# A change to a kernel

A Trainium2 kernel in Tile for eight cores. Each change is traced through the code before it is run; then its result is given, and at the end why.

## The inputs

From the reference program:

~~~python
D_MODEL = 1024
BATCH = 1
SEQ = 512
DEPTH = 1
CHUNK = 64
HEAD_DIM = 64
H_SB = 8
H_CH = 8
W_SB = H_SB * HEAD_DIM
W_CH = H_CH * HEAD_DIM
MIX_WIDTH = W_SB + W_CH
LOOKBACK = 8
BAND = (LOOKBACK + 1) * CHUNK
REL_CLIP = 128
Q_BLOCK = 128
D_FF = 2816
PLE_DIM = 256
EPS = 1e-6
NEG_INF = -1e30
kernel_name = "hybrid_stickbreak_chunkattn_macaron_block"
_drawn_inputs = setup_float32
def setup_float32(seed: int = 0) -> dict:
    key = jax.random.key(0)
    ks = jax.random.split(key, 24)
    f32 = jnp.float32
    def w(k, shape, fan_in):
        return jax.random.normal(k, shape, f32) * (fan_in ** -0.5)
    def gain(k, n):
        return 1.0 + 0.05 * jax.random.normal(k, (DEPTH, n), f32)
    return {
        "x": jax.random.normal(ks[0], (BATCH, SEQ, D_MODEL), f32),
        "p": jax.random.normal(ks[1], (DEPTH, BATCH, SEQ, PLE_DIM), f32),
        "g_ffn1_pre": gain(ks[2], D_MODEL),
        "g_ffn1_post": gain(ks[3], D_MODEL),
        "w_ffn1_gate": w(ks[4], (DEPTH, D_MODEL, D_FF), D_MODEL),
        "w_ffn1_up": w(ks[5], (DEPTH, D_MODEL, D_FF), D_MODEL),
        "w_ffn1_down": w(ks[6], (DEPTH, D_FF, D_MODEL), D_FF),
        "g_mix_pre": gain(ks[7], D_MODEL),
        "g_mix_post": gain(ks[8], D_MODEL),
        "w_in": w(ks[9], (DEPTH, D_MODEL, 3 * MIX_WIDTH), D_MODEL),
        "g_out_sb": gain(ks[10], W_SB),
        "g_out_ch": gain(ks[11], W_CH),
        "rel_bias": 0.02 * jax.random.normal(ks[12], (DEPTH, H_CH, 2 * REL_CLIP + 1), f32),
        "w_out": w(ks[13], (DEPTH, MIX_WIDTH, D_MODEL), MIX_WIDTH),
        "g_ffn2_pre": gain(ks[14], D_MODEL),
        "g_ffn2_post": gain(ks[15], D_MODEL),
        "w_ffn2_gate": w(ks[16], (DEPTH, D_MODEL, D_FF), D_MODEL),
        "w_ffn2_up": w(ks[17], (DEPTH, D_MODEL, D_FF), D_MODEL),
        "w_ffn2_down": w(ks[18], (DEPTH, D_FF, D_MODEL), D_FF),
        "w_ple_proj": w(ks[19], (DEPTH, PLE_DIM, D_MODEL), PLE_DIM),
        "w_ple_gate": w(ks[20], (DEPTH, D_MODEL, D_MODEL), D_MODEL),
        "g_ple_post": gain(ks[21], D_MODEL),
    }
def setup_float32(seed=0):
    import zlib
    import numpy as np
    out = dict(_drawn_inputs(seed))
    spreads = {}
    factors = {'rel_bias': 8.0, 'g_ffn2_pre': 2.837, 'g_ffn2_post': 4.064, 'g_ple_post': 2.999}
    for name, (base, spread) in spreads.items():
        noise = np.random.default_rng([zlib.crc32(name.encode()), seed]).standard_normal(out[name].shape)
        drawn = base * np.exp(spread * noise) if base else spread * noise
        out[name] = __import__('jax').numpy.asarray(drawn.astype(out[name].dtype))
    for name, factor in factors.items():
        out[name] = (out[name] * factor).astype(out[name].dtype)
    return out
def setup_inputs():
    return {k: jnp.asarray(v).astype(jnp.bfloat16) for k, v in setup_float32(0).items()}
~~~

## The kernel

This version passes the check below.

~~~python
import numpy as np
import ml_dtypes
import concourse.bass as bass
from concourse import mybir
BF = mybir.dt.bfloat16
F32 = mybir.dt.float32
A = mybir.ActivationFunctionType
OP = mybir.AluOpType
AX = mybir.AxisListType
ET = mybir.EngineType
ALL8 = ("core_a", "core_b", "hbm")
GROUPS = [list(range(8))]
EPS = 1e-6
NEG = -1e30
def input_shard_spec():
    return {
        "w_ffn1_gate": (None, None, ALL8),
        "w_ffn1_up": (None, None, ALL8),
        "w_ffn1_down": (None, ALL8, None),
        "w_ffn2_gate": (None, None, ALL8),
        "w_ffn2_up": (None, None, ALL8),
        "w_ffn2_down": (None, ALL8, None),
        "rel_bias": (None, ALL8, None),
    }
def _consts():
    p = np.arange(128)
    ident = (p[:, None] == p[None, :]).astype(np.float32)
    sel = np.zeros((128, 2, 32), np.float32)
    for m in range(2):
        for q in range(128):
            sel[q, m, m * 16 + q % 16] = 1.0
    negl = -(p[:, None] >= p[None, :]).astype(np.float32)
    negones = -np.ones((128, 128), np.float32)
    maskneg = np.where(p[:, None] >= p[None, :], NEG, 0.0).astype(np.float32)
    anti = ident[:, ::-1].copy()
    blk2 = (p[:, None] // 64 == np.arange(2)[None, :]).astype(np.float32) / 512.0
    onehot = (p[:, None] == p[None, :] // 32).astype(np.float32)
    late = np.concatenate([sel.reshape(128, 64), negl, negones, maskneg, anti, blk2, onehot], axis=1)
    quad = (p[:, None] % 32 == p[None, :] % 32).astype(np.float32) / 1024.0
    return ident.astype(ml_dtypes.bfloat16), late.astype(ml_dtypes.bfloat16), quad
def kernel(tc, ins, outs):
    nc = tc.nc
    early_np, late_np, quad_np = _consts()
    early_d = nc.inline_tensor(early_np, name="kearly")
    late_d = nc.inline_tensor(late_np, name="klate")
    quad_d = nc.inline_tensor(quad_np, name="kquad")
    brow_d = nc.dram_tensor("bias_row", [1, 640], BF, kind="Internal")
    x = ins["x"][0]
    PE = nc.tensor
    DV = nc.vector
    AC = nc.scalar
    GP = nc.gpsimd
    SP = nc.sync
    def mm(out, lhsT, rhs, start, stop, free=False):
        return PE.matmul(out, lhsT=lhsT, rhs=rhs, start=start, stop=stop, skip_group_check=free)
    with tc.sbuf_pool(name="sb", bufs=1) as sb, tc.sbuf_pool(name="wk", bufs=2) as wk, \
            tc.psum_pool(name="ps", bufs=8) as ps, \
            tc.manual_schedule(engines={ET.PE, ET.Activation, ET.DVE, ET.Pool}):
        def bank(shape=(128, 512), dt=F32):
            return ps.tile(list(shape), dt, name="bank", tag="bank")
        def gate_on(dma, inst):
            tc.add_manual_dep(
                dma.ins, inst.ins.name,
                mybir.DependencyInfo(mybir.DependencyClass.Sync, mybir.DependencyReason.DATA),
                reason="weights after",
            )
        recv = {f: [sb.tile([128, 1024], BF, name=f"recv{f}{m}") for m in range(4)] for f in (1, 2)}
        ua = {f: [[sb.tile([128, 8, 4, 32], BF, name=f"ua{f}{T}{kh}") for kh in range(2)] for T in range(2)] for f in (1, 2)}
        oa = [sb.tile([128, 8, 32], BF, name=f"oa{T}") for T in range(2)]
        og_ = [sb.tile([128, 8, 256], BF, name=f"oall{T}") for T in range(2)]
        shared = [t[:] for f in (1, 2) for t in recv[f]] + [t[:] for f in (1, 2) for l in ua[f] for t in l]
        shared += [t[:] for t in oa] + [t[:] for t in og_]
        dz = sb.tile([128, 512], BF, name="dz")
        DV.memset(dz[:], 0.0)
        tiny = sb.tile([1, 2], F32, name="tiny")
        DV.memset(tiny[:], 0.0)
        mhalf = sb.tile([128, 2], F32, name="mhalf")
        DV.memset(mhalf[:], -0.5)
        brow = sb.tile([1, 640], BF, name="brow")
        DV.memset(brow[:], 0.0)
        def warm(n):
            b = bank()
            for _ in range(n):
                mm(b[:], dz[:, 0:128], dz[:], True, True)
        def table(func):
            AC.activation(tiny[:, 1:2], tiny[:, 0:1], func)
        xt = [sb.tile([128, 1024], BF, name=f"xt{j}") for j in range(4)]
        xperm = x.rearrange("(H s m a) d -> H m s a d", H=2, s=8, m=2, a=16)
        w1g = sb.tile([128, 8, 352], BF, name="w1g", tag="wgate")
        w1u = sb.tile([128, 8, 352], BF, name="w1u", tag="wup")
        gv = ins["w_ffn1_gate"][0].rearrange("(k p) f -> p k f", p=128)
        uv = ins["w_ffn1_up"][0].rearrange("(k p) f -> p k f", p=128)
        early = sb.tile([128, 128], BF, name="early")
        late = sb.tile([128, 706], BF, name="late")
        gst = sb.tile([8, 128], BF, name="gst")
        gst2 = sb.tile([32, 128], BF, name="gst2")
        def grow(q, dst, n, w):
            return q.dma_start(out=dst, in_=ins[n][0].rearrange("(k p) -> k p", p=w))
        SP.dma_start(out=xt[0][:], in_=xperm[0, 0])
        AC.dma_start(out=early[:], in_=early_d[:, :])
        grow(GP, gst[:], "g_ffn1_pre", 128)
        SP.dma_start(out=xt[1][:], in_=xperm[0, 1])
        table(A.Silu)
        AC.dma_start(out=w1g[:, 0:4, :], in_=gv[:, 0:4, :])
        SP.dma_start(out=w1u[:, 0:4, :], in_=uv[:, 0:4, :])
        for j in (2, 3):
            SP.dma_start(out=xt[j][:], in_=xperm[1, j - 2])
        SP.dma_start(out=w1g[:, 4:8, :], in_=gv[:, 4:8, :])
        SP.dma_start(out=w1u[:, 4:8, :], in_=uv[:, 4:8, :])
        ident = early[:, 0:128]
        sel = late[:, 0:64].rearrange("p (m t) -> p m t", m=2)
        negl = late[:, 64:192]
        negones = late[:, 192:320]
        maskneg = late[:, 320:448]
        anti = late[:, 448:576]
        blk2 = late[:, 576:578]
        onehot = late[0:4, 578:706]
        wd = {f: sb.tile([128, 3, 1024], BF, name=f"w{f}d") for f in (1, 2)}
        def load_down(f, after=None):
            w = ins[f"w_ffn{f}_down"][0]
            ds = [SP.dma_start(out=wd[f][:, 0:2, :], in_=w[0:256, :].rearrange("(k p) d -> p k d", p=128)),
                  SP.dma_start(out=wd[f][0:96, 2, :], in_=w[256:352, :])]
            if after is not None:
                for d in ds:
                    gate_on(d, after)
        load_down(1)
        SP.dma_start(out=late[:], in_=late_d[:, :])
        quad = sb.tile([128, 128], F32, name="quad")
        SP.dma_start(out=quad[:], in_=quad_d[:, :])
        gpost = {}
        pid = SP.partition_id()
        xrow = sb.tile([64, 1024], BF, name="xrow")
        for T in range(2):
            SP.dma_start(out=xrow[32 * T:32 * T + 32, :], in_=x[bass.ds(pid * 32 + 256 * T, 32), :])
        GPOST = ("g_ffn1_post", "g_mix_post", "g_ffn2_post", "g_ple_post")
        grow4 = sb.tile([4, 4, 256], BF, name="grow4")
        for i, n in enumerate(GPOST):
            SP.dma_start(out=grow4[:, i, :], in_=ins[n][0].rearrange("(q c) -> q c", q=4))
        xo = [sb.tile([128, 256], BF, name=f"xo{T}") for T in range(2)]
        gp4 = sb.tile([128, 4, 256], BF, name="gp4")
        gpost = {n: gp4[:, i, :] for i, n in enumerate(GPOST)}
        win = sb.tile([128, 8, 6, 64], BF, name="win")
        wiv = ins["w_in"][0].rearrange("(k p) (b c) -> p k b c", p=128, b=6)
        for b, dst in enumerate((0, 2, 4, 1, 3, 5)):
            SP.dma_start(out=win[:, :, dst, :], in_=wiv[:, :, b, bass.ds(pid * 64, 64)])
        rbrow = sb.tile([1, 257], BF, name="rbrow")
        SP.dma_start(out=rbrow[:], in_=ins["rel_bias"][0])
        winf = win[:].rearrange("p k b d -> p k (b d)")
        ptok = sb.tile([64, 256], BF, name="ptok")
        for T in range(2):
            SP.dma_start(out=ptok[32 * T:32 * T + 32, :], in_=ins["p"][0, 0][bass.ds(pid * 32 + 256 * T, 32), :])
        wo = sb.tile([128, 8, 1024], BF, name="wo")
        wov = ins["w_out"][0].rearrange("(h r d) n -> h d r n", h=2, r=8)
        def load_wo(rh, after):
            for h in range(2):
                gate_on(SP.dma_start(out=wo[64 * h:64 * h + 64, 4 * rh:4 * rh + 4, :], in_=wov[h, :, 4 * rh:4 * rh + 4, :]), after)
        gT = sb.tile([128, 40], F32, name="gT")
        xT = sb.tile([128, 8, 512], BF, name="xT")
        warm(9)
        gps = bank((128, 8), BF)
        PE.transpose(gps[:], gst[:], ident[0:8, 0:8])
        def rs_pow(e, name, n=1):
            r = wk.tile([128, n], F32, name=name)
            GP.tensor_tensor(r[:], e, mhalf[:, 0:n], OP.pow)
            return r
        def stat_tile(j):
            sa = wk.tile([128, 1], F32, name=f"xsa{j}")
            sc = wk.tile([128, 1], F32, name=f"xsc{j}")
            ja = wk.tile([128, 512], BF, name="xja")
            jc = wk.tile([128, 512], BF, name="xjc")
            AC.activation(ja[:], xt[j][:, 0:512], A.Square, accum_out=sa[:])
            DV.scalar_tensor_tensor(jc[:], xt[j][:, 512:1024], 1.0, xt[j][:, 512:1024], OP.mult, OP.mult, accum_out=sc[:])
            e = wk.tile([128, 1], F32, name=f"xe{j}")
            DV.tensor_scalar(e[:], sa[:], sc[:], 1024 * EPS, OP.add, OP.add)
            return rs_pow(e[:], f"xr{j}")
        def diag_tile(j, r):
            dg = wk.tile([128, 128], BF, name=f"xdg{j}")
            DV.tensor_scalar(dg[:], ident, r[:], 32.0, OP.mult, OP.mult)
            return dg
        def turn_tile(j, dg):
            dst = xT[:, :, 128 * j:128 * j + 128]
            for hh in range(2):
                tp = bank((128, 4, 128))
                for k in range(4):
                    kk = 4 * hh + k
                    mm(tp[:, k, :], xt[j][:, 128 * kk:128 * kk + 128], dg[:], True, True)
                if hh == 0:
                    DV.tensor_tensor(dst[:, 0:4, :], tp[:], gT[:, 0:4].unsqueeze(2).to_broadcast([128, 4, 128]), OP.mult)
                else:
                    for k in range(4):
                        AC.activation(dst[:, 4 + k, :], tp[:, k, :], A.Copy, scale=gT[:, 4 + k:5 + k])
        rs = [stat_tile(j) for j in range(2)]
        dgs = [diag_tile(j, rs[j]) for j in range(2)]
        DV.tensor_copy(gT[:, 0:8], gps[:])
        for j in range(2):
            turn_tile(j, dgs[j])
        rs += [stat_tile(j) for j in (2, 3)]
        dgs += [diag_tile(j, rs[j]) for j in (2, 3)]
        for i, n in enumerate(("g_mix_pre", "g_ffn2_pre")):
            grow(GP, gst2[8 * i:8 * i + 8, :], n, 128)
        grow(GP, gst2[16:24, 0:64], "g_out_sb", 64)
        grow(GP, gst2[16:24, 64:128], "g_out_ch", 64)
        grow(GP, gst2[24:32, :], "g_ffn2_post", 128)
        MT = ((0, 128), (128, 128), (256, 96))
        hid = {f: sb.tile([128, 3, 512], BF, name=f"hid{f}", tag="hid") for f in (1, 2)}
        part = [sb.tile([128, 1024], BF, name=f"part{m}", tag=f"part{m}") for m in range(4)]
        gate = {}
        with tc.collective(replica_groups=GROUPS, shared_outs=shared, sems=24) as cc:
            sems = iter(cc.sems)
            def send(dst, src, **pat):
                s = next(sems)
                inc = cc.remote_dma_broadcast_einops(dst, src, remote_sem=s, **pat)
                return s, inc
            def land(token, dst):
                cc.wait_inc(token[0], token[1], acquire=[dst])
            def ffn_up(f, T, rhs_of, wg, wu, mid=None):
                bs = [bank() for _ in MT]
                def evac(m):
                    cn = MT[m][1]
                    s = wk.tile([128, 256], BF, name="silu")
                    AC.activation(s[0:cn, :], bs[m][0:cn, 0:256], A.Silu)
                    dst, a, b = hid[f][0:cn, m, 256 * T:256 * T + 256], s[0:cn, :], bs[m][0:cn, 256:512]
                    if f == 2:
                        dst = dst.rearrange("p (mm s a) -> p s mm a", mm=2, s=8)
                        a, b = (z.rearrange("p (s mm a) -> p s mm a", mm=2, s=8) for z in (a, b))
                    DV.tensor_tensor(dst, a, b, OP.mult)
                order = [(k, m) for k in range(4) for m in range(3)] + [(k, m) for m in range(3) for k in range(4, 8)]
                for n, (k, m) in enumerate(order):
                    c0, cn = MT[m]
                    for g, w in enumerate((wg, wu)):
                        i = mm(bs[m][0:cn, 256 * g:256 * g + 256], w[:, k, c0:c0 + cn], rhs_of(k),
                               k == 0 and g == 0, k == 7, free=True)
                        gate.setdefault((f, T, n // 3), i)
                    if k == 7:
                        evac(m)
                    if (n + 1) / 3 in (mid or {}):
                        for fn in mid[(n + 1) / 3]:
                            fn()
            def ffn_down(f, m, split, mid=None):
                bks = [bank(), bank()]
                def part_mm(h, ks):
                    for k in ks:
                        c0, cn = MT[k]
                        i = mm(bks[h][:], hid[f][0:cn, k, 128 * m:128 * m + 128], wd[f][0:cn, k, 512 * h:512 * h + 512],
                               k == 0, k == 2)
                        gate.setdefault((f, "down", m), i)
                fresh = m % 2 == 0
                if fresh:
                    part_mm(0, (0, 1))
                    part_mm(1, (0, 1))
                for h in range(2):
                    b = bks[h]
                    part_mm(h, (2,) if fresh else (0, 1, 2))
                    c = slice(512 * h, 512 * h + 512)
                    if h == 0:
                        DV.tensor_copy(part[m][:, c], b[:])
                    else:
                        AC.activation(part[m][:, c], b[:], A.Copy)
                    for fn in (mid or {}).get(h, ()):
                        fn()
                    if split or h == 1:
                        c = c if split else slice(0, 1024)
                        land(send(recv[f][m][:, c], part[m][:, c], rearrange="R (S a) c -> S (R a) c"), recv[f][m][:, c])
            def sumsq(src, name, scale=1.0, out=None):
                s = out if out is not None else wk.tile([128, 1], F32, name=name)[:]
                junk = wk.tile([128, 256], BF, name="rjunk")
                AC.activation(junk[:], src, A.Square, scale=scale, accum_out=s)
                return s
            def fold(f, T, cb):
                for j in range(2):
                    for q in range(4):
                        mm(cb[32 * q:32 * q + 32, 0:256], sel[:, j, :], recv[f][2 * T + j][:, 256 * q:256 * q + 256],
                           j == 0, j == 1, free=True)
            def chain(T, src, gp, resid, nm, weight, ssx, hold, first=None):
                if first is not None:
                    first()
                n = 1 if ssx is None else 4
                st = wk.tile([128, 4], F32, name="st4")
                if ssx is not None:
                    DV.tensor_scalar(st[:, 3:4], ssx, 256 * EPS, None, OP.add)
                sumsq(src, "", 1.0 / weight, out=st[:, 0:1])
                t = wk.tile([128, 256], F32, name="pn_t")
                DV.tensor_tensor(t[:], src, gp, OP.mult)
                if ssx is not None:
                    sumsq(t[:], "", out=st[:, 1:2])
                    junk2 = wk.tile([128, 256], BF, name="rjunk3")
                    DV.scalar_tensor_tensor(junk2[:], t[:], 2.0, resid, OP.mult, OP.mult, accum_out=st[:, 2:3])
                yield
                kb = bank((128, 8))
                mm(kb[:, 0:n], quad[:], st[:, 0:n], True, True, free=True)
                e = wk.tile([128, 1], F32, name="ne")
                DV.tensor_scalar(e[:], kb[:, 0:1], EPS / weight ** 2, None, OP.add)
                r = rs_pow(e[:], "nr")
                h = sb.tile([128, 256], BF, name=f"{nm}{T}")
                hold["h"] = h
                if ssx is None:
                    DV.scalar_tensor_tensor(h[:], t[:], r[:], resid, OP.mult, OP.add)
                    return
                s3 = wk.tile([128, 3], F32, name="s3")
                DV.tensor_copy(s3[:], kb[:, 1:4])
                r2 = wk.tile([128, 1], F32, name="r2")
                DV.reciprocal(r2[:], e[:])
                d3 = wk.tile([128, 1], F32, name="d3")
                DV.tensor_scalar(d3[:], s3[:, 0:1], r2[:], s3[:, 2:3], OP.mult, OP.add)
                yield
                q = wk.tile([128, 1], F32, name="q2")
                DV.tensor_scalar(q[:], s3[:, 1:2], r[:], d3[:], OP.mult, OP.add)
                rr = rs_pow(q[:], "nr2")
                DV.scalar_tensor_tensor(h[:], t[:], r[:], resid, OP.mult, OP.add)
                hold["r"] = rr
                yield
            def turn_h(h, d, cb):
                for j in range(2):
                    mm(cb[:, 256 + 128 * j:384 + 128 * j], h[:, 128 * j:128 * j + 128], d, True, True, free=True)
                return cb[:, 256:512].rearrange("p (j q t) -> p q j t", j=2, q=4)
            def diag(hold):
                hold["d"] = wk.tile([128, 128], BF, name="diag")
                DV.tensor_scalar(hold["d"][:], ident, hold["r"][:], None, OP.mult)
            def gather(f, T, hold, g0):
                pT = turn_h(hold["h"], hold["d"][:], hold["cb"])
                u = sb.tile([128, 4, 2, 32], BF, name=f"u{f}{T}")
                g = gT[:, g0:g0 + 8].rearrange("p (q j) -> p q j", q=4).unsqueeze(3)
                for kh in range(2):
                    qs = slice(2 * kh, 2 * kh + 2)
                    DV.tensor_tensor(u[:, qs], pT[:, qs], g[:, qs].to_broadcast([128, 2, 2, 32]), OP.mult)
                    land(send(ua[f][T][kh][:].rearrange("p r k t -> p r (k t)"),
                              u[:, qs].rearrange("p q j t -> p (q j t)"), repeat="R p f -> S p R f"), ua[f][T][kh][:])
            def hsq(h, name):
                s = sb.tile([128, 1], F32, name=name)
                return sumsq(h[:], "", out=s[:])
            qT = sb.tile([128, 512], BF, name="qT")
            kT = sb.tile([128, 512], BF, name="kT")
            v = sb.tile([128, 4, 128], BF, name="v")
            def qkv(T):
                qb, kb, vb = bank((128, 256)), bank((128, 256)), bank((128, 256))
                c = slice(256 * T, 256 * T + 256)
                def qk(kh):
                    for k in range(4 * kh, 4 * kh + 4):
                        rhs = ua[1][T][kh][:, :, k % 4, :]
                        i = mm(qb[:], winf[:, k, 0:128], rhs, k == 0, k == 7)
                        gate.setdefault(("qkv", T, kh), i)
                        mm(kb[:], winf[:, k, 128:256], rhs, k == 0, k == 7)
                def vv(kh):
                    for k in range(4 * kh, 4 * kh + 4):
                        for r in range(8):
                            p0 = 32 * (r % 4)
                            c0 = 128 * (r // 4)
                            mm(vb[p0:p0 + 32, c0:c0 + 128], ua[1][T][kh][:, r, k % 4, :], winf[:, k, 256:384],
                               k == 0 and r < 4, k == 7, free=True)
                qk(0)
                vv(0)
                yield
                qk(1)
                yield
                AC.activation(qT[:, c], qb[:], A.Copy, scale=0.125)
                DV.tensor_copy(kT[:, c], kb[:])
                yield
                vv(1)
                yield
                DV.tensor_copy(v[:, 2 * T:2 * T + 2, :].rearrange("p a b -> p (a b)"), vb[:])
            btile = sb.tile([128, 512], BF, name="btile")
            class Attention:
                def __init__(self, T):
                    self.T, self.nkt = T, 2 * T + 2
                    self.lo, self.hi = 256 * T, 256 * T + 256
                    self.q0 = {kt: max(self.lo, 128 * kt) for kt in range(self.nkt)}
                    self.qts = (2 * T + 1, 2 * T)
                    self.nmax, self.es, self.P, self.dg, self.pb, self.ptT = {}, {}, {}, {}, {}, {}
                def zreg(self, kt, a=None):
                    a = self.q0[kt] if a is None else a
                    o = 256 * (kt % 2)
                    return self.zb[kt // 2][:, o + a - self.q0[kt]:o + self.hi - self.q0[kt]]
                def sreg(self, t, kt):
                    o = 256 * kt
                    return t[:, o:o + self.hi - self.q0[kt]]
                def width(self, b):
                    return 384 if b == self.T else 512
                def z(self):
                    self.z_sb()
                    self.z_ch()
                def z_sb(self):
                    T, nkt = self.T, self.nkt
                    self.zb = [bank() for _ in range(T + 1)]
                    for kt in reversed(range(nkt)):
                        mm(self.zreg(kt), kT[0:64, 128 * kt:128 * kt + 128], qT[0:64, self.q0[kt]:self.hi],
                           kt % 2 == 1, False, free=True)
                        if kt >= 2 * T:
                            mm(self.zreg(kt)[:, 0:128], ident, maskneg, False, True, free=True)
                def z_ch(self):
                    T, qts = self.T, self.qts
                    if T == 0:
                        c = bank()
                        self.creg = {1: c[:, 0:256], 0: c[:, 256:384]}
                    else:
                        self.creg = {qt: bank()[:, 0:128 * qt + 128] for qt in qts}
                    for qt in qts:
                        mm(self.creg[qt], qT[64:128, 128 * qt:128 * qt + 128], kT[64:128, 0:128 * qt + 128],
                           T == 1 or qt == 1, False, free=True)
                def bias(self):
                    for qt in self.qts:
                        mm(self.creg[qt], anti, btile[:, 128 * (3 - qt):512], False, True, free=True)
                def softplus(self):
                    T = self.T
                    self.sp = sb.tile([128, 512 * (T + 1)], BF, name=f"sp{T}")
                    for b in reversed(range(T + 1)):
                        w = self.width(b)
                        AC.activation(self.sp[:, 512 * b:512 * b + w], self.zb[b][:, 0:w], A.Softplus)
                def rowmax(self, qt):
                    self.nmax[qt] = wk.tile([128, 1], F32, name=f"nmax{qt}")
                    DV.tensor_reduce(self.nmax[qt][:], self.creg[qt], AX.X, OP.max, negate=True)
                def cumsum(self):
                    for kt in reversed(range(self.nkt)):
                        mm(self.zreg(kt), negl, self.sreg(self.sp, kt), False, True, free=True)
                        for kp in range(kt + 1, self.nkt):
                            mm(self.zreg(kt, self.q0[kp]), negones, self.sreg(self.sp, kp), False, True, free=True)
                def exps(self):
                    self.exp_ch()
                    self.exp_sb()
                def exp_ch(self):
                    for qt in self.qts:
                        self.P[qt] = sb.tile([128, 128 * qt + 128], BF, name=f"P{qt}")
                        self.es[qt] = wk.tile([128, 1], F32, name=f"esum{qt}")
                        AC.activation(self.P[qt][:], self.creg[qt], A.Exp, bias=self.nmax[qt][:], accum_out=self.es[qt][:])
                def exp_sb(self):
                    T = self.T
                    self.at = sb.tile([128, 512 * (T + 1)], BF, name=f"at{T}")
                    for b in range(T + 1):
                        w = self.width(b)
                        AC.activation(self.at[:, 512 * b:512 * b + w], self.zb[b][:, 0:w], A.Exp)
                def recip(self, qt):
                    ri = wk.tile([128, 1], F32, name=f"erec{qt}")
                    DV.reciprocal(ri[:], self.es[qt][:])
                    self.dg[qt] = wk.tile([128, 128], BF, name=f"edg{qt}")
                    DV.tensor_scalar(self.dg[qt][:], ident, ri[:], None, OP.mult)
                def pt(self, qt):
                    self.pb[qt] = bank()
                    for kt in range(qt + 1):
                        c = slice(128 * kt, 128 * kt + 128)
                        mm(self.pb[qt][:, c], self.P[qt][:, c], self.dg[qt][:], True, True, free=True)
                def pt_evac(self, qt):
                    w = 128 * qt + 128
                    self.ptT[qt] = sb.tile([128, w], BF, name=f"ptT{qt}")
                    DV.tensor_copy(self.ptT[qt][:], self.pb[qt][:, 0:w])
                def pv(self):
                    T, nkt = self.T, self.nkt
                    ob = bank((128, 256))
                    for kt in range(nkt):
                        mm(ob[0:64, self.q0[kt] - self.lo:256], v[:, kt, 0:64], self.sreg(self.at, kt), kt == 0, kt == nkt - 1,
                           free=True)
                    n = 0
                    for qt in self.qts:
                        for kt in range(qt + 1):
                            c = 128 * qt - self.lo
                            mm(ob[64:128, c:c + 128], v[:, kt, 64:128], self.ptT[qt][:, 128 * kt:128 * kt + 128],
                               n == 0, kt == qt, free=True)
                            n += 1
                    osb = sb.tile([128, 256], BF, name=f"osb{T}")
                    DV.tensor_copy(osb[:], ob[:])
                    land(send(oa[T][:], osb[:].rearrange("p (s t) -> p s t", s=8), rearrange="R p S t -> S p R t"), oa[T][:])
            def w_out(T, hold):
                sq = sb.tile([128, 8, 32], BF, name=f"osq{T}")
                AC.activation(sq[:], oa[T][:], A.Square)
                og = sb.tile([128, 8, 32], BF, name=f"og{T}")
                DV.tensor_tensor(og[:], oa[T][:], gT[:, 24:32].unsqueeze(2).to_broadcast([128, 8, 32]), OP.mult)
                ssr = sb.tile([128, 32], BF, name=f"ssr{T}")
                with nc.allow_low_precision("eight squares, averaged over 512"):
                    DV.tensor_reduce(ssr[:], sq[:].rearrange("p r t -> p t r"), AX.X, OP.add)
                cb = bank()
                Fs = (cb, bank())
                stb = bank((128, 8))
                for r in range(8):
                    for q in range(4):
                        for e in range(2):
                            i = mm(Fs[e][32 * q:32 * q + 32, 0:256], og[64 * e:64 * e + 64, r, :],
                               wo[64 * e:64 * e + 64, r, 256 * q:256 * q + 256], r == 0, r == 7, free=True)
                    gate.setdefault(f"wo{T}", i)
                    if r == 1:
                        for q in range(4):
                            mm(stb[32 * q:32 * q + 32, 0:2], ssr[:], blk2, True, True, free=True)
                        e2 = wk.tile([128, 2], F32, name="one")
                        DV.tensor_scalar(e2[:], stb[:, 0:2], EPS, None, OP.add)
                        ors = rs_pow(e2[:], "onr", n=2)
                fb = wk.tile([128, 256], F32, name="fb")
                AC.activation(fb[:], Fs[1][:, 0:256], A.Copy, scale=ors[:, 1:2])
                f2 = wk.tile([128, 256], F32, name="f2")
                DV.scalar_tensor_tensor(f2[:], cb[:, 0:256], ors[:, 0:1], fb[:], OP.mult, OP.add)
                hold["f"], hold["cb"] = f2, cb
            H1 = [{}, {}]
            H2 = [{}, {}]
            H3 = [{}, {}]
            S = {}
            def adv(g):
                return lambda: next(g, None)
            xss = [None, None]
            def chain1(T):
                cb = bank()
                H1[T]["cb"] = cb
                return chain(T, cb[:, 0:256], gpost["g_ffn1_post"], xo[T][:], "h1", 0.5, xss[T], H1[T],
                             first=lambda: fold(1, T, cb))
            def late_chain(make):
                box = []
                def step():
                    if not box:
                        box.append(make())
                    next(box[0], None)
                return step
            def setup():
                gps2 = bank((128, 32), BF)
                PE.transpose(gps2[:], gst2[:], ident[0:32, 0:32])
                DV.tensor_copy(gT[:, 8:40], gps2[:])
                DV.tensor_scalar(brow[:, 0:384], brow[:, 0:384], rbrow[:, 256:257], None, OP.add)
                rv = rbrow[:, 1:256]
                DV.tensor_copy(brow[:, 384:639], bass.AP(rv.tensor, rv.offset + 254, [rv.ap[0], [-1, 255]]))
                xb = bank()
                for T in range(2):
                    for q in range(4):
                        mm(xb[32 * q:32 * q + 32, 256 * T:256 * T + 256], ident[0:64, 32 * T:32 * T + 32],
                           xrow[:, 256 * q:256 * q + 256], True, True, free=True)
                for T in range(2):
                    AC.activation(xo[T][:], xb[:, 256 * T:256 * T + 256], A.Copy)
                for i in range(2):
                    gb = bank()
                    mm(gb[:], onehot, grow4[:, 2 * i:2 * i + 2, :].rearrange("p a b -> p (a b)"), True, True)
                    DV.tensor_copy(gp4[:, 2 * i:2 * i + 2, :].rearrange("p a b -> p (a b)"), gb[:])
                for T in range(2):
                    xss[T] = hsq(xo[T], f"xoss{T}")
            ffn_up(1, 0, lambda k: xT[:, k, 0:256], w1g, w1u,
                   {5: [lambda: turn_tile(2, dgs[2])], 6: [lambda: turn_tile(3, dgs[3])]})
            for m in (0, 1):
                ffn_down(1, m, False)
            c1A = late_chain(lambda: chain1(0))
            ffn_up(1, 1, lambda k: xT[:, k, 256:512], w1g, w1u,
                   {1: [setup], 7 / 3: [c1A], 11 / 3: [c1A], 13 / 3: [c1A], 16 / 3: [lambda: diag(H1[0])],
                    18 / 3: [lambda: gather(1, 0, H1[0], 8)]})
            SP.dma_start(out=brow_d[:, :], in_=brow[:])
            SP.dma_start(out=btile[:], in_=bass.AP(brow_d, 0, [[1, 128], [1, 512]]))
            load_wo(0, gate[(1, 1, 0)])
            ffn_down(1, 2, False)
            ffn_down(1, 3, True)
            table(A.Softplus)
            DV.memset(btile[64:128, 448:512], NEG)
            qkvA = qkv(0)
            next(qkvA)
            next(qkvA)
            next(qkvA)
            c1B = late_chain(lambda: chain1(1))
            c1B()
            next(qkvA)
            load_wo(1, gate[("qkv", 0, 0)])
            attA = Attention(0)
            attA.z_sb()
            c1B()
            attA.softplus()
            attA.z_ch()
            attA.bias()
            attA.rowmax(1)
            c1B()
            attA.rowmax(0)
            attA.cumsum()
            diag(H1[1])
            attA.exps()
            warm(3)
            gather(1, 1, H1[1], 8)
            attA.recip(1)
            attA.recip(0)
            next(qkvA, None)
            warm(2)
            attA.pt(1)
            attA.pt_evac(1)
            attA.pt(0)
            attA.pt_evac(0)
            warm(1)
            attA.pv()
            h1ss = [hsq(H1[T]["h"], f"h1ss{T}") for T in range(2)]
            table(A.Softplus)
            qkvB = qkv(1)
            next(qkvB)
            w_out(0, H2[0])
            next(qkvB)
            w2g = sb.tile([128, 8, 352], BF, name="w2g", tag="wgate")
            w2u = sb.tile([128, 8, 352], BF, name="w2u", tag="wup")
            gate_on(SP.dma_start(out=w2g[:], in_=ins["w_ffn2_gate"][0].rearrange("(k p) f -> p k f", p=128)), gate[("qkv", 1, 0)])
            gate_on(SP.dma_start(out=w2u[:], in_=ins["w_ffn2_up"][0].rearrange("(k p) f -> p k f", p=128)), gate[("qkv", 1, 0)])
            def chain2(T):
                return chain(T, H2[T]["f"][:], gpost["g_mix_post"], H1[T]["h"][:], "h2", 1.0, h1ss[T], H2[T])
            c2A = chain2(0)
            attB = Attention(1)
            next(c2A)
            next(qkvB)
            next(qkvB)
            next(c2A)
            attB.z_sb()
            next(c2A)
            attB.softplus()
            attB.z_ch()
            attB.bias()
            diag(H2[0])
            gather(2, 0, H2[0], 16)
            attB.rowmax(3)
            attB.cumsum()
            attB.rowmax(2)
            attB.exps()
            attB.recip(3)
            warm(2)
            attB.pt(3)
            attB.recip(2)
            attB.pt_evac(3)
            next(qkvB, None)
            table(A.Silu)
            def pt_B():
                attB.pt(2)
                attB.pt_evac(2)
            def wout_B():
                w_out(1, H2[1])
                S["c2B"] = chain2(1)
                next(S["c2B"])
            def step2B():
                next(S["c2B"])
            ffn_up(2, 0, lambda k: ua[2][0][k // 4][:, :, k % 4, :], w2g, w2u,
                   {2 / 3: [pt_B], 5 / 3: [attB.pv], 11 / 3: [wout_B], 15 / 3: [step2B], 17 / 3: [step2B],
                    20 / 3: [lambda: diag(H2[1])], 22 / 3: [lambda: gather(2, 1, H2[1], 16)]})
            load_down(2, gate[(2, 0, 2)])
            ffn_down(2, 0, False)
            ffn_down(2, 1, False)
            wp = sb.tile([128, 2, 1024], BF, name="wp")
            wg = sb.tile([128, 8, 1024], BF, name="wg")
            gate_on(SP.dma_start(out=wp[:], in_=ins["w_ple_proj"][0].rearrange("(k p) n -> p k n", p=128)), gate["wo1"])
            for h in range(4):
                gate_on(SP.dma_start(
                    out=wg[:, 2 * h:2 * h + 2, :],
                    in_=ins["w_ple_gate"][0, 256 * h:256 * h + 256, :].rearrange("(k p) n -> p k n", p=128)), gate["wo1"])
            ppT = bank((128, 2, 64), BF)
            for k in range(2):
                PE.transpose(ppT[:, k, :], ptok[:, 128 * k:128 * k + 128], ident[0:64, 0:64])
            pTs = sb.tile([128, 2, 64], BF, name="pTs")
            DV.tensor_copy(pTs[:], ppT[:])
            proj = sb.tile([128, 512], F32, name="proj")
            def ple_proj():
                pb = bank()
                for T in range(2):
                    for k in range(2):
                        for q in range(4):
                            mm(pb[32 * q:32 * q + 32, 256 * T:256 * T + 256], pTs[:, k, 32 * T:32 * T + 32],
                               wp[:, k, 256 * q:256 * q + 256], T == 0 and k == 0, k == 1, free=True)
                AC.activation(proj[:], pb[:], A.Copy)
            def chain3(T):
                cb = bank()
                H3[T]["cb"] = cb
                return chain(T, cb[:, 0:256], gpost["g_ffn2_post"], H2[T]["h"][:], "h3", 0.5, None, H3[T],
                             first=lambda: fold(2, T, cb))
            def gate_mm(gt, lhs, ks):
                for k in ks:
                    for q in range(4):
                        mm(gt[32 * q:32 * q + 32, :], lhs[:, k, :], wg[:, k, 256 * q:256 * q + 256], k == 0, k == 7, free=True)
            def ple_norm_in(T, gate_in):
                th = wk.tile([128, 256], F32, name="th")
                AC.activation(th[:], gate_in, A.Tanh, scale=0.5)
                e = wk.tile([128, 256], F32, name="e")
                DV.scalar_tensor_tensor(e[:], th[:], 1.0, proj[:, 256 * T:256 * T + 256], OP.add, OP.mult)
                ss = sumsq(e[:], "ess")
                t = wk.tile([128, 256], F32, name="et")
                DV.tensor_tensor(t[:], e[:], gpost["g_ple_post"], OP.mult)
                return ss, t
            def ple_norm_out(T, ss, t, h3):
                rbk = bank((128, 8))
                mm(rbk[:, 0:1], quad[:], ss, True, True, free=True)
                ee = wk.tile([128, 1], F32, name="ne")
                DV.tensor_scalar(ee[:], rbk[:, 0:1], 4 * EPS, None, OP.add)
                r = rs_pow(ee[:], "nr")
                o = sb.tile([128, 256], BF, name=f"o{T}")
                DV.scalar_tensor_tensor(o[:], t[:], r[:], h3[:], OP.mult, OP.add)
                ov = outs[0][0, 256 * T:256 * T + 256, :].rearrange("(r t) (q c) -> q t r c", r=8, q=4)
                for qq in range(2):
                    p = slice(64 * qq, 64 * qq + 64)
                    land(send(og_[T][p], o[p, :], repeat="R p f -> S p R f"), og_[T][p])
                for q in range(4):
                    eng = AC if T == 1 and q % 2 else SP
                    eng.dma_start(out=ov[q], in_=og_[T][32 * q:32 * q + 32])
            def ple_first():
                cb = H3[0]["cb"]
                h3 = H3[0]["h"]
                pT = turn_h(h3, ident, cb)
                h3T = sb.tile([128, 8, 32], BF, name="h3T0")
                DV.tensor_copy(h3T[:].rearrange("p (q j) t -> p q j t", q=4), pT)
                yield
                gt = bank((128, 256))
                gate_mm(gt, h3T, range(8))
                ss, t = ple_norm_in(0, gt[:])
                yield
                ple_norm_out(0, ss, t, h3)
            def ple_resid():
                hb = bank()
                pT = turn_h(H2[1]["h"], ident, hb)
                h2T = sb.tile([128, 8, 32], BF, name="h2T")
                DV.tensor_copy(h2T[:].rearrange("p (q j) t -> p q j t", q=4), pT)
                yield
                gt = bank((128, 256))
                gate_mm(gt, h2T, range(8))
                AC.activation(hg[:], gt[:], A.Copy)
            def fold_T(fb, j, kh):
                for k in range(4 * kh, 4 * kh + 4):
                    mm(fb[:, k, :], recv[2][2 + j][:, 128 * k:128 * k + 128], sel[:, j, :], j == 0 and k == 0, j == 1, free=True)
            def ple_last(hg):
                cb = bank((128, 256))
                fb = bank((128, 8, 32))
                tT = sb.tile([128, 8, 32], BF, name="tT")
                gc = gT[:, 32:40].unsqueeze(2)
                def fold_j(j, qs):
                    for q in qs:
                        mm(cb[32 * q:32 * q + 32, :], sel[:, j, :], recv[2][2 + j][:, 256 * q:256 * q + 256],
                           j == 0, j == 1, free=True)
                fold_T(fb, 0, 0)
                fold_T(fb, 0, 1)
                fold_j(0, range(4))
                fold_T(fb, 1, 0)
                fold_j(1, (0, 1))
                fold_T(fb, 1, 1)
                fold_j(1, (2, 3))
                ss = sumsq(cb[:], "rss", 2.0)
                gt = bank((128, 256))
                for kh in range(2):
                    ks = slice(4 * kh, 4 * kh + 4)
                    DV.tensor_tensor(tT[:, ks, :], fb[:, ks, :], gc[:, ks].to_broadcast([128, 4, 32]), OP.mult)
                gate_mm(gt, tT, range(4))
                kb = bank((128, 8))
                mm(kb[:, 0:1], quad[:], ss, True, True, free=True)
                gate_mm(gt, tT, range(4, 8))
                e = wk.tile([128, 1], F32, name="ne")
                DV.tensor_scalar(e[:], kb[:, 0:1], 4 * EPS, None, OP.add)
                r = rs_pow(e[:], "nr")
                t = wk.tile([128, 256], F32, name="pn_t")
                DV.tensor_tensor(t[:], cb[:], gpost["g_ffn2_post"], OP.mult)
                lg = sb.tile([128, 256], F32, name="lg")
                DV.scalar_tensor_tensor(lg[:], gt[:], r[:], hg[:], OP.mult, OP.add)
                h3 = sb.tile([128, 256], BF, name="h31")
                DV.scalar_tensor_tensor(h3[:], t[:], r[:], H2[1]["h"][:], OP.mult, OP.add)
                ss2, t2 = ple_norm_in(1, lg[:])
                ple_norm_out(1, ss2, t2, h3)
            hg = sb.tile([128, 256], F32, name="hg")
            pR = late_chain(ple_resid)
            c3A = late_chain(lambda: chain3(0))
            pA = late_chain(ple_first)
            ffn_up(2, 1, lambda k: ua[2][1][k // 4][:, :, k % 4, :], w2g, w2u,
                   {2: [ple_proj], 3: [pR], 4: [c3A], 5: [c3A], 7: [pA], 8: [pA]})
            ffn_down(2, 2, False)
            ffn_down(2, 3, True)
            pR()
            pA()
            ple_last(hg)
~~~

## The check

Each version is built for the chip and then run in the instruction-level simulator with its race detector on. The run must end, and the outputs must be finite and agree with the reference within bounds. A version can fail by a data race, a semaphore race, a deadlock, NaN or inf, wrong values, a read of memory that it has not written, or a refusal by the build. The simulator fills memory that was never written with NaN and refuses most reads of bytes that still belong to an earlier tile. Tile gives a tile its slot at its first write; tiles of one tag take their slots in the order in which the code first writes them, while other ready work may be reordered; a deadlock over slots is found when the kernel is built.

## Change 1, to the kernel above

~~~diff
--- before.py
+++ after.py
@@ -348,12 +348,13 @@
                             mm(vb[p0:p0 + 32, c0:c0 + 128], ua[1][T][kh][:, r, k % 4, :], winf[:, k, 256:384],
                                k == 0 and r < 4, k == 7, free=True)
                 qk(0)
-                vv(0)
                 yield
                 qk(1)
                 yield
                 AC.activation(qT[:, c], qb[:], A.Copy, scale=0.125)
                 DV.tensor_copy(kT[:, c], kb[:])
+                yield
+                vv(0)
                 yield
                 vv(1)
                 yield
@@ -530,8 +531,8 @@
                 ffn_down(1, m, False)
             c1A = late_chain(lambda: chain1(0))
             ffn_up(1, 1, lambda k: xT[:, k, 256:512], w1g, w1u,
-                   {1: [setup], 7 / 3: [c1A], 11 / 3: [c1A], 13 / 3: [c1A], 16 / 3: [lambda: diag(H1[0])],
-                    18 / 3: [lambda: gather(1, 0, H1[0], 8)]})
+                   {1: [setup], 7 / 3: [c1A], 13 / 3: [c1A], 15 / 3: [c1A], 18 / 3: [lambda: diag(H1[0])],
+                    20 / 3: [lambda: gather(1, 0, H1[0], 8)]})
             SP.dma_start(out=brow_d[:, :], in_=brow[:])
             SP.dma_start(out=btile[:], in_=bass.AP(brow_d, 0, [[1, 128], [1, 512]]))
             load_wo(0, gate[(1, 1, 0)])
@@ -544,18 +545,19 @@
             next(qkvA)
             next(qkvA)
             c1B = late_chain(lambda: chain1(1))
+            next(qkvA)
             c1B()
             next(qkvA)
             load_wo(1, gate[("qkv", 0, 0)])
             attA = Attention(0)
             attA.z_sb()
+            attA.z_ch()
             c1B()
             attA.softplus()
-            attA.z_ch()
             attA.bias()
             attA.rowmax(1)
+            attA.rowmax(0)
             c1B()
-            attA.rowmax(0)
             attA.cumsum()
             diag(H1[1])
             attA.exps()
@@ -601,7 +603,7 @@
             attB.rowmax(2)
             attB.exps()
             attB.recip(3)
-            warm(2)
+            next(qkvB)
             attB.pt(3)
             attB.recip(2)
             attB.pt_evac(3)
@@ -625,10 +627,11 @@
             wp = sb.tile([128, 2, 1024], BF, name="wp")
             wg = sb.tile([128, 8, 1024], BF, name="wg")
             gate_on(SP.dma_start(out=wp[:], in_=ins["w_ple_proj"][0].rearrange("(k p) n -> p k n", p=128)), gate["wo1"])
-            for h in range(4):
+            def load_wg(h, after):
                 gate_on(SP.dma_start(
                     out=wg[:, 2 * h:2 * h + 2, :],
-                    in_=ins["w_ple_gate"][0, 256 * h:256 * h + 256, :].rearrange("(k p) n -> p k n", p=128)), gate["wo1"])
+                    in_=ins["w_ple_gate"][0, 256 * h:256 * h + 256, :].rearrange("(k p) n -> p k n", p=128)), after)
+            load_wg(0, gate["wo1"])
             ppT = bank((128, 2, 64), BF)
             for k in range(2):
                 PE.transpose(ppT[:, k, :], ptok[:, 128 * k:128 * k + 128], ident[0:64, 0:64])
@@ -741,7 +744,7 @@
             c3A = late_chain(lambda: chain3(0))
             pA = late_chain(ple_first)
             ffn_up(2, 1, lambda k: ua[2][1][k // 4][:, :, k % 4, :], w2g, w2u,
-                   {2: [ple_proj], 3: [pR], 4: [c3A], 5: [c3A], 7: [pA], 8: [pA]})
+                   {1 / 3: [lambda: [load_wg(h, gate[(2, 1, 0)]) for h in (1, 2, 3)]], 2: [ple_proj], 3: [pR], 4: [c3A], 5: [c3A], 7: [pA], 8: [pA]})
             ffn_down(2, 2, False)
             ffn_down(2, 3, True)
             pR()
~~~

### Trace

1. The hunks, in order.
 - `qkv`: `vv(0)` moves from the first stage to its own stage after the qT/kT evacuation. The generator gains one yield, and bank `vb` gets a later first write.
 - `ffn_up(1, 1, ...)`: the mid keys for `c1A`, `diag` and `gather` move to 7/3, 13/3, 15/3, 18/3 and 20/3. This touches the bank `cb` and `wk` tiles such as `st4`, `ne` and `diag`.
 - First attention: one extra `next(qkvA)`, `z_ch` ahead of the second `c1B`, and `rowmax(0)` ahead of the third.
 - Second attention: `warm(2)` becomes `next(qkvB)`.
 - `wg`: slices 1 to 3 are loaded inside `ffn_up(2, 1)`, gated on `gate[(2, 1, 0)]` instead of `gate["wo1"]`.

2. Do the generator stages still line up? They are now qk(0) | qk(1) | evacuation | vv(0) | vv(1) | copy to `v`. For qkvA, three `next` calls reach the evacuation, the added one runs vv(0), the one after `c1B()` runs vv(1), and `next(qkvA, None)` copies. `attA.pv()` follows that copy.
 For qkvB, one call precedes `w_out` and one follows it, and two between the `c2A` calls give the evacuation and vv(0). The replacement call gives vv(1), and `next(qkvB, None)` copies `v[:, 2:4]`. `attB.pv` runs later, at 5/3 of `ffn_up(2, 0)`. No call raises StopIteration, and every v slice is written before it is read.

3. Does splitting `vb` disturb its accumulation? In vv(0) at k=0, r=0..3 start with `k == 0 and r < 4` at partitions 0, 32, 64 and 96, columns 0..127. Each clears only its own quadrant of the bank, as the Trainium skill's PSUM page states.
 r=4..7 then write columns 128..255 without start, find clear bits and overwrite. vv(1) has k=4..7, start False, so it adds. The work now lying between the two is in other live banks, whose clears cannot reach `vb`. The sums are the same.

4. Are `qT` and `kT` ready when needed? `z_sb` and `z_ch` follow the third stage in both halves. `gate[("qkv", T, 0)]` is set by the first matmul of `qk(0)`, so `load_wo(1, ...)` and the w2 loads find their key.

5. The mid keys: n runs 0..23 and the test is `(n + 1) / 3 in mid`. 7/3 is n=6, 13/3 n=12, 15/3 equals 5.0 at n=14, 18/3 equals 6.0 at n=17, and 20/3 is n=19. Identical divisions give identical floats.
 The three `c1A` calls reach the yields after the sums, after d3 and after `hold["r"]`. `diag` at n=17 finds `r`, and `gather` at n=19 finds `d` and `h`. `setup` at n=2 still precedes the first chain call, so `xo`, `gp4`, `xss` and `gT[:, 8:16]` are written first. The order of sends, and so the semaphore that each takes from `sems`, is unchanged.

6. PSUM slots in the first half: after qb and kb are evacuated, the written banks are vb, cb (fold), zb, c, then kb of the chain. Five are live at most. `warm(3)` adds one that nothing reads, and the pt banks come after the exps have read zb and c.

7. PSUM slots in the second half. The first-write order from `w_out` is now cb, Fs[1], stb, vb, kb, zb, zb, creg[3], creg[2]. Previously vb preceded cb. Does creg[2], eight places after cb, have to wait for cb, which is read only by the later `gather(2, 0, ...)`?
 Under a strict rotation that would be a cycle on PE. Slots, however, come from a free pool.
 The passing code shows this too. In `ffn_up(2, 0)` the order is bs0, bs1, pb, bs2, ob, cb, Fs[1], stb, and then kb at 15/3 (n=14), while bs0 still receives its last matmul at n=15. A rotation would already deadlock there.
 With the pool, at creg[2] the live banks are cb, vb, two zb, creg[3] and creg[2], six in all, or seven if kb is unread. Fs[1] is freed by the `fb` activation and stb by `e2`, both traced earlier and not dependent on z_ch.
 Later, vb stays live through vv(1) beside pt(3), after the exps free zb and creg. The old code also held vb until the same copy.

8. Cross-engine order in the first half: PE runs z_sb, z_ch, the `quad` matmul, bias and cumsum. The `quad` matmul needs `st`, filled by ACT and DVE work from the first `c1B`. ACT's softplus follows that and needs only z_sb.
 DVE runs e, s3, d3, rowmax(1), rowmax(0), then the third chain step. The rowmaxes need `bias`, which needs `btile`, whose DMA and memset come before. Each edge points back in program order, so there is no cycle.
 In bank `c`, qt=1 starts and qt=0 does not (`T == 1 or qt == 1`), and the regions are 0..255 and 256..383. Both bias adds precede both rowmaxes.

9. `warm(2)` removed: its bank had no reader and no wait rode on it. vv(1) in its place reads `ua[1][1][1]`, already acquired by the `land` in `gather(1, 1, ...)` and already read by qk(1).

10. `wg`: is every slice written before it is read? Key 1/3 is n=0. The matmul at n=0 executes `gate.setdefault((2, 1, 0), i)` before the mid callbacks, so the key exists. `load_wg` closes over the kernel's `wg`, not the parameter of `ffn_up`.
 h=1..3 cover k=2..7 and `load_wg(0)` covers k=0 and 1. The first reader is the `gate_mm` in the second stage of `ple_first` at key 8 (n=23). The first `pR` at key 3 only turns h2, and its gate matmuls run after `ffn_down(2, 3)`.
 The DMA waits on a PE instruction that precedes those readers, so PE cannot be waiting on its own later work. On SP, the output stores come after these loads. The loads are plain HWDGE copies of the same shapes as before.

11. `wk` tags with two buffers: the `c1A` steps only shift. `st4`, `ne`, `q2` and `diag` have no third holder between allocation and last read, since `diag` for H1[0] is consumed at n=19 and H1[1] comes later. `silu` is written and read within each `evac`. SBUF size is unchanged.

12. Weighing: the riskiest change is the reordered first write of `vb`, which puts creg[2] eight allocations after a still-live cb. Free-pool allocation closes it, with Fs[1] and stb already released by `AC.activation(fb[:], Fs[1]...)` and `DV.tensor_scalar(e2[:], stb...)`. The new wg loads are closed by the n=0 gate and the n=23 first read. No fault is met; a pass is forecast.

Verdict before the run: it passes the check (chance of passing: 91 in 100).

### Result

The version passed the check.

## Why change 1 passed

A near version read memory that it had not written, or went out of bounds:

~~~text
concourse.bass_interp.WorkerFailure: Worker process crashed during simulation: 2 (exit code 1), 3 (exit code 1), 4 (exit code 1), 5 (exit code 1), 6 (exit code 1), 7 (exit code 1), 8 (exit code 1)
Worker 2 raised RuntimeError: Attempt to read data for sbuf tensor wg_1289 (id: 216) accessed memory that's uninitialized
(The other workers' errors are in this exception's `raised`, and on stderr.)
~~~

From that version to this one:

~~~diff
--- before.py
+++ after.py
@@ -745,7 +745,5 @@
             pA = late_chain(ple_first)
             ffn_up(2, 1, lambda k: ua[2][1][k // 4][:, :, k % 4, :], w2g, w2u,
-                   {2: [ple_proj], 3: [pR], 4: [c3A], 5: [c3A], 7: [pA], 8: [pA]})
-            for h in (1, 2, 3):
-                load_wg(h, gate[(2, 1, 0)])
+                   {1 / 3: [lambda: [load_wg(h, gate[(2, 1, 0)]) for h in (1, 2, 3)]], 2: [ple_proj], 3: [pR], 4: [c3A], 5: [c3A], 7: [pA], 8: [pA]})
             ffn_down(2, 2, False)
             ffn_down(2, 3, True)
~~~

The easiest place to break was the load of `wg` slices 1 to 3, which used to run before `ffn_up(2, 1, ...)`. `load_wg(0, gate["wo1"])` fills only k=0 and 1. The callback `pA` at key 8 (n=23) runs the second stage of `ple_first`, whose `gate_mm(gt, h3T, range(8))` reads every k of `wg`.

What keeps it right is the callback at key 1/3. At n=0 it runs `load_wg(h, gate[(2, 1, 0)])` for h=1, 2, 3, so k=2 to 7 are written in program order before n=23. The gate key exists by then, because `gate.setdefault((f, T, n // 3), i)` runs before the callbacks. Tile then orders the reads after the DMAs.

The near version put those three calls after `ffn_up(2, 1, ...)`. Its n=23 reads were therefore traced before any writer of k=2 to 7, so no dependency could hold them. Worker 2's message names `wg_1289` as uninitialized. The slice is not named; k=2 is likely the first.

The deciding rule is that a dependency comes from accesses already traced, and a read without an earlier write gets none. It follows from the code's call order and the message. What a chip would do is not run.

The trace in hindsight. The forecast was right. Step 10 decided it: the loads of k=2 to 7 are issued at n=0 and first read at n=23, and the first `pR` call reads no `wg`. The near version's message bears that out.

One false detail: step 1 says the mid keys "move to 7/3, 13/3, 15/3, 18/3 and 20/3". The first `c1A` stays at 7/3; only four keys move, from 11/3, 13/3, 16/3 and 18/3 to 13/3, 15/3, 18/3 and 20/3.

Step 7's recount holds: creg[2] is the eighth tile after cb in first-write order, and bs0's last matmul is at n=15, after kb at n=14. The pass settles that this slot order builds. Its remark that cb "is read only by the later `gather(2, 0, ...)`" is false: `f2` in `w_out` reads `cb[:, 0:256]` first, and the gather's read is only the last. Step 12 ranks `vb` as riskiest, although the near version failed at `wg`.

To carry over. When a weight load is moved into or past a loop that runs callbacks, find the earliest callback that reads each slice and check that the load of that slice is traced before it, with its gate key already set.
